# Transformer layers with pooled, differential and latent attention in float32

A Trainium2 kernel in Tile, and a series of changes to it. Each change is traced through the code, then its result is given.

The kernel runs several transformer layers on 512 tokens of width 1024: attention with a pooled branch, differential attention, latent attention and feed-forward parts. Python code first records every instruction in a `Plan`; `order` then picks the recorded ops one by one with a cost model, caps such as 75 slabs of tag "s" and 8 PSUM banks, and the recorded predecessors, and `emit` issues them in that order. Most matrix operands are split into a rounded float32r part and a remainder, so that a product is a few TensorE matmuls accumulated in one PSUM bank. ScalarE makes most rounded copies and the exponentials, VectorE the remainders and reductions, GpSimd some SBUF-only products, and the sync queue most DMAs. `Chain` objects delay parts of a step, and reads and writes of the same tile order the engines.

## The inputs

The reference program's inputs, by name, type and shape:

~~~text
x: float32 [1, 512, 1024]
norm1_g: float32 [1, 1024]
w_in: float32 [1, 1024, 2056]
b_forget: float32 [1, 8]
w_pool: float32 [1, 4, 128, 128]
pool_scale: float32 [1, 512]
w_out: float32 [1, 1024, 1024]
norm2_g: float32 [1, 1024]
w_gate: float32 [1, 1024, 2816]
w_up: float32 [1, 1024, 2816]
w_down: float32 [1, 2816, 1024]
final_g: float32 [1024]
attn_norm_g_2: float32 [2, 1024]
ffn_norm_g_2: float32 [2, 1024]
da_w_qkv_2: float32 [1, 1024, 3072]
da_lam_q1_2: float32 [1, 64]
da_lam_k1_2: float32 [1, 64]
da_lam_q2_2: float32 [1, 64]
da_lam_k2_2: float32 [1, 64]
da_subln_g_2: float32 [1, 128]
da_w_o_2: float32 [1, 1024, 1024]
mla_w_in_2: float32 [1, 1024, 672]
mla_q_norm_g_2: float32 [1, 384]
mla_kv_norm_g_2: float32 [1, 256]
mla_w_uq_2: float32 [1, 384, 1536]
mla_w_ukv_2: float32 [1, 256, 2048]
mla_w_o_2: float32 [1, 1024, 1024]
ffn_w_up_2: float32 [2, 1024, 5632]
ffn_conv_w_2: float32 [2, 3, 5632]
ffn_conv_b_2: float32 [2, 5632]
ffn_w_down_2: float32 [2, 2816, 1024]
final_norm_g_2: float32 [1024]
~~~

## The kernel

This version passes the check below. Parts that the changes do not touch are left out, as marked.

~~~python
import bisect
import heapq
from contextlib import ExitStack
import numpy as np
import concourse.bass as bass
import concourse.tile as tile
from concourse import mybir
from concourse._compat import with_exitstack
F32 = mybir.dt.float32
F32R = mybir.dt.float32r
I32 = mybir.dt.int32
AF = mybir.ActivationFunctionType
ALU = mybir.AluOpType
AX = mybir.AxisListType
PSUM = bass.MemoryType.PSUM
DRAM = bass.MemoryType.DRAM
T = 512
DM = 1024
KD = DM // 128
FF = 2816
NF = FF // 128
PARTS = ((0, 8), (8, 16), (16, 22))
NSLAB = 75
NEG = -1e30
EPS = 1e-6
LAMBDA_INIT = 0.8 - 0.6 * 1.0
STOP = None
WINDOW = 1500
SLACK = 0.05
AHEAD = 1
BOOST = 100
EARLY = 0, 100, 200
NEAR = 200
GCOLS = {}
# ... lines 35 to 44 left out
NG = _gcols()
NA = GCOLS["cw0"][0]
class View:
# ... lines 48 to 50 left out
    @property
    def shape(self):
        return self.dummy.shape
    def __getitem__(self, i):
# ... lines 55 to 59 left out
    def bitcast(self, dt):
        return View(self.buf, self.path + (("bitcast", dt, {}),), self.dummy, self.rows)
    def to_broadcast(self, shape):
        return View(self.buf, self.path + (("to_broadcast", shape, {}),), np.broadcast_to(np.int8(0), shape), self.rows)
    def grid(self, *n):
        ax = "abcd"[:len(n)]
        pat = f"p ({' '.join(ax)} z) -> p {' '.join(ax)} z"
        return View(self.buf, self.path + (("rearrange", pat, dict(zip(ax, n))),),
                    np.broadcast_to(np.int8(0), (self.shape[0], *n, self.shape[1] // int(np.prod(n)))), self.rows)
# ... lines 69 to 73 left out
class Buf:
    def __init__(self, pool, cap, shape, dt, name, tag):
        self.pool, self.cap, self.shape, self.dt, self.name, self.tag = pool, cap, shape, dt, name, tag
        self.psum = cap == "ps"
# ... lines 78 to 81 left out
class Op:
    __slots__ = ("eng", "name", "args", "kw", "n", "prio", "preds", "succs", "bufs", "cost", "ready", "end", "nwait", "hold", "port", "costs")
class Engine:
    def __init__(self, plan, key, real):
# ... lines 86 to 90 left out
class Plan:
    def __init__(self, nc, caps):
# ... lines 93 to 99 left out
        self.either = Engine(self, "EITHER", None)
    def add(self, eng, name, args, kw):
        op = Op()
        op.eng, op.name, op.args, op.kw, op.n = eng, name, args, kw, len(self.ops)
# ... lines 104 to 138 left out
    def price(self, op, outs, ins):
        size = lambda v: int(np.prod(v.shape[1:]))
        o = outs[0]
        aps = [v for v in ins if isinstance(v, View)]
        n = size(o)
        if "dma" in op.name:
            return 0.48
        if op.eng == "PE":
            f = 1 if aps[0].buf.dt == F32R else 4 if op.name == "matmul" else 2
            return max(f * (n * 0.000426 + 0.009), 0.22 if f == 4 else 0.1)
        full = [v for v in aps if size(v) > 1]
        psum = any(v.buf.psum for v in aps)
        if op.eng == "ACT":
            return (0.05 if psum else 0.093) + n / 1200 + 0.093 * (len(aps) - len(full[:1]) + len(outs) - 1)
        if op.eng == "POOL":
            if op.args[-1] == ALU.pow:
                return 0.3 + 0.141 * n
            return 0.144 + n * (0.00103 if op.name == "tensor_scalar" else 0.0021 if op.name == "tensor_tensor" else 0.0033)
        if op.name == "reduce_max":
            n = size(full[0])
        if op.name == "tensor_scalar" and not psum and n > 16:
            return 0.13 + n / 1920
        return 0.066 + n / 960 + (0.06 if op.name == "scalar_tensor_tensor" and n > 16 else 0)
    def order(self):
        ops, N = self.ops, len(self.ops)
        first, last, load, slots = {}, {}, {}, {}
        for c in self.caps:
            load[c] = np.zeros(N + 1, np.int32)
        bufs = {}
# ... lines 168 to 170 left out
        for b in bufs:
            b.first, b.last, b.left, b.since, b.done = b.ops[0].n, b.ops[-1].n, len(b.ops), None, 0.0
            if b.cap in load:
                load[b.cap][b.first:b.last + 1] += 1
        for c, k in self.caps.items():
            assert load[c].max() <= k, (c, load[c].max())
            slots[c] = [0.0] * k
        LAT = {"PE": 0.2, "DVE": 0.15, "ACT": 0.2, "POOL": 0.2, "SP": 0.0}
        SELF = {"PE": 0.0, "DVE": 0.08, "ACT": 0.12, "POOL": 0.1, "SP": 0.0}
        TO_PE = 0.15
        free = dict.fromkeys(self.engines, 0.0)
        port = {"DVE": 0.0, "POOL": 0.0}
        other = {"DVE": "POOL", "POOL": "DVE"}
        avail = {e: [] for e in self.engines}
        held = []
        done = [False] * (N + 1)
        oldest, dma = 0, 0.0
        out = []
        def push(op):
            for e in op.costs:
                bisect.insort(avail[e], (op.prio, op.n, op))
        for op in ops:
            op.nwait, op.ready = len(op.preds), 0.0
            if not op.nwait:
                heapq.heappush(held, (op.hold, op.n, op))
        for _ in range(N):
            while held and held[0][0] < oldest:
                push(heapq.heappop(held)[2])
            best = None
            for e, l in avail.items():
                tf, cand = free[e], None
                if best is not None and tf >= best[0]:
                    continue
                for item in l:
                    op = item[2]
                    t = max(tf, op.ready, port[other[e]] if op.port else 0.0)
                    if cand is not None and t >= cand[0]:
                        continue
                    ok = True
                    if len(op.costs) > 1 and e == "POOL":
                        td = max(free["DVE"], op.ready, port["POOL"] if op.port else 0.0)
                        for other_op in avail["DVE"]:
                            if other_op is item:
                                break
                            if other_op[2].ready <= td:
                                td += other_op[2].costs["DVE"]
                        if td + op.costs["DVE"] <= t + op.costs["POOL"]:
                            continue
                    for b in op.bufs:
                        if b.since is None and b.cap in load:
                            ld = load[b.cap]
                            if not slots[b.cap] or (b.first > oldest and ld[oldest:b.first].max() >= self.caps[b.cap]):
                                ok = False
                                break
                            t = max(t, slots[b.cap][0])
                    if ok and (cand is None or t < cand[0] - SLACK):
                        cand = (t, item)
                        if t <= tf + SLACK:
                            break
                if cand is not None and (best is None or cand[0] < best[0]):
                    best = (*cand, e)
            t, item, e = best
            op = item[2]
            for f in op.costs:
                avail[f].remove(item)
            op.eng, op.cost = e, op.costs[e]
            for b in op.bufs:
                if b.since is None:
                    b.since = oldest
                    if b.cap in load:
                        load[b.cap][oldest:b.first] += 1
                        heapq.heappop(slots[b.cap])
            end = free[e] = t + op.cost
            if op.port:
                port[e] = end
            if "dma" in op.name:
                nb = 4 * max(int(np.prod(v.shape)) for v in op.args[:2])
                dma = max(end + 1.2, dma) + nb / 300e3
                end = dma + 0.6
            op.end = end
# ... lines 251 to 267 left out
    def emit(self):
        real = lambda v: v.real() if isinstance(v, View) else v
        for op in self.order():
            for b in op.bufs:
                if b.real is None:
                    b.real = b.pool.tile(list(b.shape), b.dt, tag=b.tag, name=b.name)
# ... lines 274 to 281 left out
    def __init__(self, a, b):
        self.t = a, b
# ... lines 284 to 287 left out
class Item:
    def __init__(self, fn, chunks=(), cost=0.0, window=WINDOW):
        self.fn, self.chunks, self.cost, self.early, self.window = fn, list(chunks), cost, 0, window
class Chain:
# ... lines 292 to 297 left out
    def step(self):
        if self.st:
            self.st.pop(0)[1]()
            self._book()
    def finish(self):
        while self.st:
            self.st.pop(0)[1]()
class Pair:
    def __init__(self):
        self.hi = self.lo = self.chain = None
    def get(self):
        if self.chain is not None:
            self.chain.finish()
        return self.hi, self.lo
class Acc:
    def __init__(self, kern, total, ts):
        self.k, self.total, self.ts, self.done, self.ps = kern, total, ts, 0, None
    def add(self, wh, wl, h):
        if self.ps is None:
            self.ps = self.k.pj()[:, 0:self.ts.stop - self.ts.start]
# ... lines 318 to 321 left out
class Kern:
    def __init__(self, ctx, tc, D, out):
        self.nc = Plan(tc.nc, {"s": NSLAB, "ps": 8, "ws": 3, "wh": 4, "wl": 4, "sm": 48})
        self.D, self.out = D, out
        pool = lambda name, bufs, **k: ctx.enter_context(tc.tile_pool(name=name, bufs=bufs, **k))
# ... lines 327 to 330 left out
        self.tick, self.queue, self.lows = 0, [], {}
    def buf(self, pool, shape, dt=F32, name=None, tag=None, cap=None):
        self.n += 1
        name = name or f"{pool}{self.n}"
        return Buf(self.pools[pool], cap or pool, shape, dt, name, tag or name).view()
    def S(self, dt=F32):
        return self.buf("s", [128, T], dt, tag="s")
    def R(self):
        return self.S(F32R)
    def pj(self):
        return self.buf("ps", [128, T], tag="ps")
    def sm(self, w=4, dt=F32):
        return self.buf("sm", [128, 4], dt, tag="sm")[:, 0:w]
    def const(self, shape, dt=F32, name=None):
        return self.buf("c", shape, dt, name=name)
    def g(self, name, k=0, n=1, p=128):
        o = GCOLS[name][0] + k
        if o < NA:
            return self.gc[0][0:p, o:o + n]
        return self.gc[1][0:p, o - NA:o - NA + n]
# ... lines 351 to 355 left out
    def lo(self, out, x, hi):
        self.nc.vector.tensor_tensor(out, x, hi.bitcast(F32), ALU.subtract)
    def split(self, x, scale=None, d=1, pre=()):
        p, rows = Pair(), slice(0, x.shape[0])
        def hi():
            p.hi = self.R()[rows]
            kw = {} if scale is None else {"scale": scale}
            self.nc.scalar.activation(p.hi, x, AF.Copy, **kw)
        def lo():
            p.lo = self.R()[rows]
            if scale is None:
                self.lo(p.lo, x, p.hi)
            else:
                self.nc.vector.scalar_tensor_tensor(p.lo, x, scale, p.hi.bitcast(F32), ALU.mult, ALU.subtract)
# ... lines 370 to 384 left out
    def rsqrt(self, src, n, w, eps=None):
        V = self.nc.vector
# ... lines 387 to 393 left out
    def sums(self, *accs):
        ps, n = self.pj(), accs[0].shape[1] // 128
        for j in range(n):
            for q, acc in enumerate(accs):
                self.nc.tensor.matmul(ps[:, j:j + 1], acc[:, j * 128:(j + 1) * 128], self.ones, start=q == 0,
                                      stop=q == len(accs) - 1)
        return ps[:, 0:n]
    def spread(self, col):
        V, mm = self.nc.vector, self.nc.tensor.matmul
        n = col.shape[1]
        hi, lo = self.sm(n, F32R), self.sm(n)
        V.tensor_copy(hi, col)
        V.tensor_tensor(lo, col, hi.bitcast(F32), ALU.subtract)
        ps = self.pj()[:, 0:128 * n]
        for e, c in enumerate((hi.bitcast(F32), lo)):
            d = self.R()[:, 0:128 * n]
            self.nc.either.tensor_tensor(d.grid(n), self.ident.grid(1).to_broadcast([128, n, 128]),
                              c.grid(n).to_broadcast([128, n, 128]), ALU.mult)
            mm(ps, self.ones128, d, start=e == 0, stop=e == 1)
        return ps
    def square_sum(self, acc, x, first, scale=None):
        nc = self.nc
        kw = {} if scale is None else {"scale": scale}
        if first:
            nc.scalar.activation(acc, x, AF.Square, **kw)
        else:
            sq = self.S()
            nc.scalar.activation(sq, x, AF.Square, **kw)
            nc.either.tensor_tensor(acc, acc, sq, ALU.add)
    def w_dma(self, c):
        c.st = self.buf("ws", [128, 1024], tag="ws")
        self.nc.sync.dma_start(c.st[:, :c.w], c.ap)
    def w_hi(self, c):
        if c.keep:
            c.hi = Wide(self.R(), self.R())
            for q in range(0, c.w, 512):
                cs = slice(q, min(q + 512, c.w))
                self.nc.scalar.activation(c.hi[:, cs], c.st[:, cs], AF.Copy)
            return
        c.hi = self.buf("wh", [128, 1024], F32R, tag="wh")
        if c.thin:
            st, both = c.st[:, :c.w].grid(KD), c.hi[:, :2 * c.w].grid(KD, 2)
            self.nc.scalar.activation(both[:, :, 0, :], st, AF.Copy)
            self.nc.vector.tensor_tensor(both[:, :, 1, :], st, both[:, :, 0, :].bitcast(F32), ALU.subtract)
            return
# ... lines 439 to 479 left out
    def wchunks(self, name):
        ap = self.D[name]
        out = [Chunk(ap[i * 128:(i + 1) * 128, :]) for i in range(ap.shape[0] // 128)]
        for c, low in zip(out, self.lows.get(name, ())):
            c.low = low
        return out
# ... lines 486 to 506 left out
            def fn():
                for q in range(lo, hi):
                    c0 = off + q * M
                    a.add(ch.hi[:, c0:c0 + M], ch.lo[:, c0:c0 + M], hs[ks[q]])
                if hi == len(ks):
                    done(a.ps)
# ... lines 513 to 530 left out
    def thin_items(self, ch, hs, done):
        ch.thin = True
        st = {}
        def fn():
            mm = self.nc.tensor.matmul
            ps = st["ps"] = self.pj()
            for k in range(KD):
                w = ch.hi[:, 64 * k:64 * k + 64]
                for q, h in enumerate(hs[k].get()):
                    mm(ps[0:64], w, h, start=k + q == 0, stop=k + q == KD)
        def add():
            a, ps = self.S()[0:32], st["ps"]
            self.nc.scalar.activation(a, ps[32:64], AF.Copy)
# ... lines 544 to 567 left out
    def norm_in(self, st, k, x, g, g_sq=None, near=WINDOW):
        st["h"][k] = self.split(x, g)
        def sq():
            self.nc.window = near
            for name, scale in (("acc", None),) + ((("acc2", g_sq),) if g_sq is not None else ()):
# ... lines 573 to 586 left out
    def attn_steps(self, units, lag=2):
        nc, V = self.nc, self.nc.vector
        N = len(units)
        def logits(u, i):
            w = (i + 1) * 128
            lgs = []
            for qk in u["qk"]:
                lg = self.pj()
                qk(lg, i, w)
                lgs.append(lg)
            return lgs
        def expo(u, i, lgs):
            w = (i + 1) * 128
            E, R = u.setdefault("E", {}), u.setdefault("R", [self.sm(4) for _ in lgs])
            E[i] = []
            for lg, rs in zip(lgs, R):
                nb = self.sm(1)
                p = self.S()
                V.tensor_tensor_reduce(p[:, :w], lg[:, :w], self.masks[u["mask"]][:, T - w:], -1.0, 3e38,
                                       ALU.add, ALU.min, accum_out=nb)
                nc.scalar.activation(p[:, :w], p[:, :w], AF.Exp, bias=nb, scale=-1.0, accum_out=rs[:, i:i + 1])
                E[i].append(p)
        def weights(u, i):
            w = (i + 1) * 128
            P = u["E"].pop(i)
            p, rs = P[0], u["R"][0][:, i:i + 1]
            if len(P) == 2:
                rc = self.sm(1)
                V.reciprocal(rc, u["R"][1][:, i:i + 1])
                V.scalar_tensor_tensor(rc, rc, rs, self.neglam, ALU.mult, ALU.mult)
                V.scalar_tensor_tensor(p[:, :w], P[1][:, :w], rc, p[:, :w], ALU.mult, ALU.add)
            else:
                rc = self.sm(1)
                V.reciprocal(rc, rs)
                u["eng"].tensor_scalar(p[:, :w], p[:, :w], rc, 1.0, ALU.mult, ALU.mult)
            u.setdefault("P", {})[i] = p
        def trans(u, j):
            tp = self.pj()
            for i in range(j, 4):
                nc.tensor.transpose(tp[:, (i - j) * 128:(i - j + 1) * 128], u["P"][i][:, j * 128:(j + 1) * 128], self.ident)
            w = (4 - j) * 128
            ph = self.R()
            nc.scalar.activation(ph[:, :w], tp[:, :w], AF.Copy)
            def lo():
                pl = self.R()
                self.lo(pl[:, :w], tp[:, :w], ph[:, :w])
                u.setdefault("PT", {})[j] = (ph, pl)
            return lo
        def pv(u, j):
            if j == 0:
                u["pv"] = self.pj()
            ph, pl = u["PT"].pop(j)
            w = (4 - j) * 128
            out = u["pv"][:, j * 128:]
            mm = nc.tensor.matmul
            if u["M"] == 64:
                v = u["v"](j)
                mm(out, v, ph[:, :w], start=(j == 0), stop=False)
                mm(out, v, pl[:, :w], start=False, stop=(j == 3))
                return
            vh, vl = u["v"](j)
            mm(out, vh, ph[:, :w], start=(j == 0), stop=False)
            mm(out, vh, pl[:, :w], start=False, stop=False)
            mm(out, vl, ph[:, :w], start=False, stop=(j == 3))
        LT = 4 + lag
        LP = LT + 2
        n_post = len(units[0].get("post", ()))
        steps = []
        for s in range(4 * N + LP + n_post):
            def at(x):
                return (units[x // 4], x % 4) if 0 <= x < 4 * N else None
            def fn(s=s):
                t, p, w, l = at(s - LT), at(s - LP), at(s - lag), at(s)
                lo = trans(*t) if t else None
                if w:
                    weights(*w)
                if p:
                    pv(*p)
                lgs = logits(*l) if l else None
                if l:
                    expo(*l, lgs)
                if lo:
                    lo()
                if p and p[1] == 3:
                    p[0]["done"](p[0]["pv"])
                for q in range(n_post):
                    e = at(s - LP - 1 - q)
                    if e and e[1] == 3:
                        e[0]["post"][q]()
            steps.append(Item(fn, cost=1.0))
        return steps
    def v_pack(self, ps, scale=None):
# ... lines 679 to 695 left out
    def head_out(self, O, h, pv, st):
        e = h % 2
        r, other = slice(64 * e, 64 * e + 64), slice(64 - 64 * e, 128 - 64 * e)
        if e == 0:
            st["b"], st["o"] = self.S(), self.S()
        b, o = st["b"], st["o"]
        self.nc.scalar.activation(b[r], pv[other], AF.Copy)
        self.nc.vector.tensor_tensor(o[r], pv[r], b[r], ALU.add)
        if e == 1:
            O[h // 2] = self.split(o)
# ... lines 706 to 727 left out
    def consts(self):
# ... lines 729 to 740 left out
        V = nc.vector
# ... lines 742 to 750 left out
    def tail_linear(self, wname, O, X, kgroup, defer, on_done, scale=None):
        ch = self.wchunks(wname)
        def done(m):
            def f(ps):
                if scale:
                    self.nc.vector.scalar_tensor_tensor(X[m], X[m], scale(m), ps, ALU.mult, ALU.add)
                else:
                    self.nc.vector.tensor_tensor(X[m], ps, X[m], ALU.add)
                if on_done:
                    on_done(m)
            return f
        return self.tile_items([(ch[m // 2], m % 2 * 512, kgroup, 128, done(m)) for m in range(8)], O, defer=defer)
    def block1(self):
# ... lines 764 to 766 left out
        X = {}
# ... lines 768 to 796 left out
            def f(ps):
                t = self.S()
                if dst is q:
                    V.scalar_tensor_tensor(t, ps, 0.125, st["b"], ALU.mult, ALU.mult)
                else:
                    V.tensor_tensor(t, ps, st["b"], ALU.mult)
                dst[n] = self.pair_q(t, ct[n % 2]) if dst is q else self.pair_k(t, dt[n % 2])
            return f
        def qk_spec(n):
            return [(wq[2 * n], 0, range(KD), 128, qk_done(q, n)), (wq[2 * n + 1], 0, range(KD), 128, qk_done(kk, n))]
# ... lines 807 to 835 left out
        def unit(h):
            n, e = h // 2, h % 2
            def qk(lg, i, w):
                if i == 0:
                    cn["ch"].finish()
                    c, z = cn["c"][h:h + 33:32].bitcast(F32), 64 - 64 * e
                    nc.sync.dma_start(ct[n % 2][e][z + 2:z + 4].bitcast(F32), c)
                    nc.sync.dma_start(dt[n % 2][e][z:z + 2].bitcast(F32), c)
                self.pair_logits(lg, q[n], kk[n], e, i, w)
            def done(pv):
                self.head_out(O, h, pv, hst)
            return {"qk": [qk], "eng": nc.either, "M": 64, "done": done, "mask": 0,
                    "v": lambda j: v[j][h // 4][:, h % 4 * 128:h % 4 * 128 + 128]}
        wu = self.wchunks("w_u")
        wp = self.wchunks("w_pool")[0]
        pooled = {}
        def u_done(gi):
            def f(ps):
                t = self.S()
                V.tensor_tensor(t, ps, st["b"], ALU.mult)
                a, d, W = t, 1, 2 << gi
                while d < W:
                    b = self.S()
                    nc.scalar.activation(b[:, 0:d], a[:, 0:d], AF.Copy)
                    nc.either.tensor_tensor(b[:, d:], a[:, d:], a[:, :T - d], ALU.add)
                    a, d = b, 2 * d
                o = self.S()
                V.scalar_tensor_tensor(o[:, 16:], a[:, 16:], 1.0 / W, t[:, 16:], ALU.mult, ALU.subtract)
                V.tensor_tensor(o[:, 0:16], a[:, 0:16], self.invc[:, gi * 16:gi * 16 + 16], ALU.mult)
                V.tensor_tensor(o[:, 0:16], o[:, 0:16], t[:, 0:16], ALU.subtract)
                pooled[gi] = self.split(o)
# ... lines 867 to 869 left out
            def f(ps):
                O[4 + gi] = self.split(ps, self.g("pscale", gi))
# ... lines 872 to 886 left out
    def ffn(self, X, st, kind, layer, on_x, halves=None):
# ... lines 888 to 909 left out
            def fn(ps):
                t, stages = scaled(ps) if kind == "glu" else conv(ps, f)
                s = self.S()
                tmp[f] = s, Chain(self, [*stages, (0, lambda: nc.scalar.activation(s, t, AF.Silu))])
            return fn
        def u_done(f):
            def fn(ps):
                t, stages = scaled(ps) if kind == "glu" else conv(ps, 22 + f)
                s, ch = tmp.pop(f)
                a = self.S()
                def mul():
                    ch.finish()
                    V.tensor_tensor(a, s, t, ALU.mult)
                A[f] = self.split(a, pre=[*stages, (0, mul)], d=2)
            return fn
        for p, (f0, f1) in enumerate(PARTS):
# ... lines 926 to 934 left out
            if last and halves:
                for c in wdn:
                    c.keep = True
                for e in range(2):
                    ts = slice(T // 2 * e, T // 2 * e + T // 2)
                    items += self.tile_items([(wdn[m], 0, range(f0, f1), 128, halves(X, m, e, ts)) for m in range(8)],
                                             A, defer=2 - 2 * e, ts=ts)
                break
            def done(m, last=last):
                def f(ps):
                    V.tensor_tensor(X[m], ps, X[m], ALU.add)
                    if last:
                        on_x(m)
                return f
            items += self.tile_items([(wdn[m], 0, range(f0, f1), 128, done(m)) for m in range(8)], A, defer=2)
        return items
    def rope_stages(self, ps, C, Sn, half, d=1):
        nc, V = self.nc, self.nc.vector
        s, a = [self.S()[0:ps.shape[0]] for _ in range(2)]
        def mix():
            V.stream_shuffle(s, ps, [(j + half) % (2 * half) if j < 2 * half else j for j in range(32)])
            V.tensor_tensor(a, ps, C(), ALU.mult)
            V.tensor_tensor(s, s, Sn(), ALU.mult)
        def add():
            V.tensor_tensor(a, a, s, ALU.add)
        return a, [(d, mix), (1, add)]
    def rope(self, ps, C, Sn, half):
        a, stages = self.rope_stages(ps, C, Sn, half)
        return self.split(a, pre=stages)
    def pair_q(self, x, c, stages=()):
        rs = slice(0, 64), slice(64, 128)
        t = {"a": [self.R(), self.R()], "c": c}
        copy = lambda out, x: self.nc.gpsimd.tensor_scalar(out, x.bitcast(F32), 1.0, 1.0, ALU.mult, ALU.mult)
        def hi():
            t["h"], t["l"] = self.R(), self.R()
            self.nc.scalar.activation(t["h"], x, AF.Copy)
            for e in range(2):
                self.nc.scalar.activation(c[e][rs[e]], x[rs[e]], AF.Copy)
        def lo():
            self.lo(t["l"], x, t["h"])
            for e in range(2):
                self.nc.scalar.activation(t["a"][e][rs[1 - e]], t["l"][rs[e]].bitcast(F32), AF.Copy)
                copy(t["a"][e][rs[e]], t["h"][rs[e]])
        t["chain"] = Chain(self, [*stages, (0, hi), (1, lo)])
        return t
    def pair_k(self, x, d, stages=()):
        rs = slice(0, 64), slice(64, 128)
        t = {"b": [self.R(), self.R()], "d": d}
        def hi():
            if d[0] is d[1]:
                t["h"] = self.R()
                self.nc.scalar.activation(t["h"], x, AF.Copy)
            for e in range(2):
                for r in rs:
                    self.nc.scalar.activation(t["b"][e][r], x[rs[e]], AF.Copy)
        def lo():
            if d[0] is d[1]:
                self.lo(d[0], x, t["h"])
                return
            for e in range(2):
                self.lo(d[e][rs[e]], x[rs[e]], t["b"][e][rs[e]])
        t["chain"] = Chain(self, [*stages, (0, hi), (1, lo)])
        return t
    def pair_logits(self, lg, q, k, e, i, w):
        q["chain"].finish()
        k["chain"].finish()
        ts = slice(i * 128, (i + 1) * 128)
        self.nc.tensor.matmul(lg[:, :w], q["a"][e][:, ts], k["b"][e][:, :w], start=True, stop=False)
        self.nc.tensor.matmul(lg[:, :w], q["c"][e][:, ts], k["d"][e][:, :w], start=False, stop=True)
    def diff(self, X, st, xd):
        nc, V = self.nc, self.nc.vector
        items, q, kk, v, O, tb, sb = [], {}, {}, {}, {}, {}, {}
        zeroed = []
        def na():
# ... lines 1009 to 1014 left out
            r2 = self.rsqrt(ms, DM, 4)
            col = self.sm()
            V.tensor_tensor(col, r1, r2, ALU.mult)
            st["r1"] = self.const([128, 4], F32, "r1p")
# ... lines 1019 to 1021 left out
            st["colp"] = colp
        def nb():
            ps = self.spread(st["colp"])
            b = self.S()
            nc.scalar.activation(b, ps, AF.Copy)
            tb["Ck"], tb["Sk"] = self.S(), self.S()
            nc.either.tensor_tensor(tb["Ck"], tb["Cq"], b, ALU.mult)
            nc.either.tensor_tensor(tb["Sk"], tb["Sq"], b, ALU.mult)
            nc.either.tensor_scalar(tb["Cq"], tb["Ck"], 0.125, 1.0, ALU.mult, ALU.mult)
            nc.either.tensor_scalar(tb["Sq"], tb["Sk"], 0.125, 1.0, ALU.mult, ALU.mult)
        def tables():
            for n in range(2):
                zeroed.append([self.R(), self.R()])
                for e in range(2):
                    nc.gpsimd.memset(zeroed[n][e][64 - 64 * e:128 - 64 * e].bitcast(F32), 0.0)
            for n, nm in (("Cq", "cos_da"), ("Sq", "sin_da")):
                tb[n] = self.S()
                nc.sync.dma_start(tb[n], self.D[nm])
            t, lam = self.S()[:, 0:128], self.S()[0:1, 0:256]
            nc.sync.dma_start(lam, self.D["lam"])
            V.tensor_tensor(t[0:1], lam[:, 0:128], lam[:, 128:256], ALU.mult)
            r = self.sm()
            V.reduce_sum(r[0:1, 0:1], t[0:1, 0:64], AX.X)
            V.reduce_sum(r[0:1, 1:2], t[0:1, 64:128], AX.X)
            e = self.sm()
            nc.scalar.activation(e[0:1, 0:2], r[0:1, 0:2], AF.Exp)
            V.tensor_tensor(e[0:1, 2:3], e[0:1, 1:2], e[0:1, 0:1], ALU.subtract)
            V.tensor_scalar(e[0:1, 3:4], e[0:1, 2:3], -LAMBDA_INIT, None, ALU.add)
            ps = self.pj()
            nc.tensor.matmul(ps[:, 0:1], self.onesrow, e[0:1, 3:4], start=True, stop=True)
            V.tensor_copy(self.neglam, ps[:, 0:1])
            V.tensor_scalar(self.og, self.g("subln"), 1.0 - LAMBDA_INIT, None, ALU.mult)
# ... lines 1054 to 1056 left out
            def f(ps):
                x, stages = self.rope_stages(ps, lambda: tb["Cq"], lambda: tb["Sq"], 8, 1 if n else 6)
                q[n] = self.pair_q(x, zeroed[n % 2], stages)
            return f
        def k_done(n):
            def f(ps):
                x, stages = self.rope_stages(ps, lambda: tb["Ck"], lambda: tb["Sk"], 8, 1 if n else 4)
                kk[n] = self.pair_k(x, [self.R()] * 2, stages)
            return f
        def qk_spec(n):
            return [(wq[2 * n], 0, range(KD), 128, q_done(n)), (wq[2 * n + 1], 0, range(KD), 128, k_done(n))]
        def v_items(half):
            def done(t, ps):
                v[t, half] = self.split(ps, st["colp"][:, t:t + 1])
            return self.vnat_items(self.wchunks(f"da_v{half}"), st["h"], range(KD), done, by=4 - 2 * half)
        items += self.tile_items(qk_spec(0), st["h"], defer=2, extra={2: [Item(na, cost=2.0)], 4: [Item(nb, cost=2.0)]})
        items += v_items(0)
        def unit(h):
            def sub(c):
                def qk(lg, i, w):
                    self.pair_logits(lg, q[h], kk[h], c, i, w)
                return qk
            def done(pv):
                o = self.S()
                nc.scalar.activation(o, pv, AF.Copy, scale=self.og)
                sq = self.S()
                nc.scalar.activation(sq, pv, AF.Square)
                sb[h] = [o, sq]
# ... lines 1085 to 1088 left out
            def norm():
                o, _, col = sb.pop(h)
                V.tensor_tensor(o, o, self.spread(col), ALU.mult)
                O[h] = self.split(o)
            hs = slice((h % 4) * 128, (h % 4) * 128 + 128)
            return {"qk": [sub(0), sub(1)], "M": 128, "mask": 1, "done": done,
                    "post": [stats, norm],
                    "v": lambda j: [x[:, hs] for x in v[j, h // 4].get()]}
        def reload():
            b1 = self.S()
            nc.scalar.activation(b1, self.spread(st["r1"]), AF.Copy)
            for k in range(KD):
                X[k] = self.S()
                nc.sync.dma_start(X[k], xd[k * 128:(k + 1) * 128, :])
            for k in range(KD):
                nc.either.tensor_tensor(X[k], X[k], b1, ALU.mult)
        w1 = self.tail_linear("da_o0", O, X, range(0, 4), 0, None, lambda m: self.g("final", m))
        qi = {n: self.tile_items(qk_spec(n), st["h"], grain=4) for n in range(1, 8)}
        vi = v_items(1)
        fill = [(0, 3, qi[1]), (0, 7, qi[2]), (0, 11, qi[3]), (0, 15, qi[4]), (0, 20, vi), (0, 19, qi[5]),
                (0, 23, qi[6]), (0, 27, qi[7]), (25, None, [Item(reload, window=NEAR)]), (25, None, w1)]
        us = [unit(h) for h in range(8)]
        items += self.weave(self.attn_steps(us), fill, EARLY[1])
        nst = {"h": {}}
        items += self.tail_linear("da_o1", O, X, range(4, 8), 3,
                                  lambda m: self.norm_in(nst, m, X[m], self.g("ffn0", m)))
        return items, nst
    def mla(self, X, st, xd):
# ... lines 1117 to 1120 left out
        def tables():
            for n, nm in (("C", "cos_mla"), ("S", "sin_mla")):
                tb[n] = self.S()
                nc.sync.dma_start(tb[n], self.D[nm])
# ... lines 1125 to 1127 left out
            def f(ps):
                t = self.S()
                V.tensor_tensor(t, ps, st["b"], ALU.mult)
                kvt[n] = t
                s, first = (stq, n == 0) if n < 3 else (stk, n == 3)
                if first:
                    s["acc"] = self.S()
                self.square_sum(s["acc"], t, first)
# ... lines 1136 to 1160 left out
        wuq, wk = self.wchunks("mla_uq"), self.wchunks("mla_uk")
        def v_items(half):
            def done(t, ps):
                v[t, half] = self.v_pack(ps)
            return self.vnat_items(self.wchunks(f"mla_v{half}"), c, [3, 4], done, by=4 - 2 * half)
        items.append(Item(q_stats))
        items += v_items(0)
        items.append(Item(q_b))
        def pe_done(p):
            def f(ps):
                rp = self.rope(ps, lambda: tb["C"], lambda: tb["S"], 16)
                for h in range(4 * p, 4 * p + 4):
                    Q[h] = Pair()
                    Q[h].hi, Q[h].lo = self.R(), self.R()
                def move():
                    rh, rl = rp.get()
                    for h in range(4 * p, 4 * p + 4):
                        r = slice(32 * (h % 4), 32 * (h % 4) + 32)
                        nc.sync.dma_start(Q[h].hi[64:96].bitcast(F32), rh[r].bitcast(F32))
                        nc.sync.dma_start(Q[h].lo[64:96].bitcast(F32), rl[r].bitcast(F32))
                kn["q", p] = Chain(self, [(6, move)])
            return f
        def qn_done(n):
            def f(ps):
                for e in range(2):
                    nc.scalar.activation(Q[2 * n + e].hi[0:64], ps[64 * e:64 * e + 64], AF.Copy)
                def lo():
                    for e in range(2):
                        self.lo(Q[2 * n + e].lo[0:64], ps[64 * e:64 * e + 64], Q[2 * n + e].hi[0:64])
                Q[2 * n].chain = Q[2 * n + 1].chain = Chain(self, [(1, lo)])
            return f
        def kn_done(n):
            def f(ps):
                pe = kn["pe"].get()
                for e in range(2):
                    p = Pair()
                    p.hi, p.lo = self.R(), self.R()
                    Kr[2 * n + e] = p
                    nc.window = NEAR
                    nc.sync.dma_start(p.hi[64:96].bitcast(F32), pe[0].bitcast(F32))
                    nc.sync.dma_start(p.lo[64:96].bitcast(F32), pe[1].bitcast(F32))
                    nc.window = WINDOW
                    nc.scalar.activation(p.hi[0:64], ps[64 * e:64 * e + 64], AF.Copy)
                def lo():
                    for e in range(2):
                        p = Kr[2 * n + e]
                        self.lo(p.lo[0:64], ps[64 * e:64 * e + 64], p.hi[0:64])
                Kr[2 * n].chain = Kr[2 * n + 1].chain = Chain(self, [(1, lo)])
            return f
        def group(p):
            pe = (wuq[2 * p], 0, [0, 1, 2], 128, pe_done(p))
            n0 = (wuq[2 * p], 384, [0, 1, 2], 128, qn_done(2 * p))
            n1 = (wuq[2 * p + 1], 0, [0, 1, 2], 128, qn_done(2 * p + 1))
            k0 = (wk[p], 0, [3, 4], 128, kn_done(2 * p))
            k1 = (wk[p], 256, [3, 4], 128, kn_done(2 * p + 1))
            return self.tile_items([pe, n0, k0], c), self.tile_items([n1, k1], c)
        def unit(h):
            def qk(lg, i, w):
                mm = nc.tensor.matmul
                ts = slice(i * 128, (i + 1) * 128)
                kn["q", h // 4].finish()
                (qh, ql), (kh, kl) = Q[h].get(), Kr[h].get()
                r = slice(0, 96)
                mm(lg[:, :w], qh[r, ts], kh[r, :w], start=True, stop=False)
                mm(lg[:, :w], qh[r, ts], kl[r, :w], start=False, stop=False)
                mm(lg[:, :w], ql[r, ts], kh[r, :w], start=False, stop=True)
            def done(pv):
                self.head_out(O, h, pv, hst)
            hs = slice(h % 4 * 128, h % 4 * 128 + 128)
            return {"qk": [qk], "eng": nc.either, "M": 64, "mask": 1, "done": done,
                    "v": lambda j: v[j, h // 8][h % 8 // 4][:, hs]}
        gr = {p: group(p) for p in range(4)}
        items += gr[0][0] + gr[0][1]
        def reload():
            for k in range(KD):
                X[k] = self.S()
                nc.sync.dma_start(X[k], xd[k * 128:(k + 1) * 128, :])
        w1 = self.tail_linear("mla_o0", O, X, range(0, 4), 0, None)
        vi = v_items(1)
# ... lines 1240 to 1246 left out
    def finish(self):
        nc, V = self.nc, self.nc.vector
        H = T // 2
        st = {0: {"y": []}, 1: {"y": []}}
        def norm(e, ts):
            s, tail = st[e], e == 1
            V.tensor_tensor(s["sum"], self.sums(s["last"]), s["sum"], ALU.add)
            col = self.rsqrt(s["sum"], DM, 2)
            b = self.S()[:, 0:H]
            if tail:
                d, ps, ps2 = self.S()[:, 0:H], self.pj()[:, 0:H], self.pj()[:, 0:H]
                V.tensor_tensor(d.grid(2), self.ident.grid(1).to_broadcast([128, 2, 128]),
                                col.grid(2).to_broadcast([128, 2, 128]), ALU.mult)
                for p in (ps, ps2):
                    nc.tensor.matmul(p, self.ones.to_broadcast([128, 128]), d, start=True, stop=True)
            else:
                ps2 = self.spread(col)
            nc.scalar.activation(b, ps2, AF.Copy)
            for q, y in enumerate(s["y"]):
                y, by = y.grid(2), (b if q == 1 or not tail else ps).grid(1).to_broadcast([128, 2, H])
                eng = nc.gpsimd if q == 1 else V
                eng.tensor_tensor(y, y, by, ALU.mult)
            for q in (0, 2, 1, 3):
                o = self.out[q * 256:q * 256 + 256, ts].rearrange("(a p) t -> p a t", p=128)
                (nc.scalar if tail and q == 2 else nc.sync).dma_start(o, s["y"][q].grid(2))
        def halves(X, m, e, ts):
            def f(ps):
                s = st[e]
                if m % 2 == 0:
                    s["y"].append(self.S())
                y, sq = s["y"][-1][:, m % 2 * H:m % 2 * H + H], self.S()[:, 0:H]
                V.tensor_tensor(y, ps, X[m][:, ts], ALU.add)
                nc.scalar.activation(sq, y, AF.Square)
                nc.scalar.activation(y, y, AF.Copy, scale=self.g("final2", m))
                if m == 0:
                    s["acc"] = sq
                elif m < KD - 1:
                    nc.gpsimd.tensor_tensor(s["acc"], s["acc"], sq, ALU.add)
                else:
                    s["last"] = sq
                if m == KD - 2:
                    s["sum"] = self.sm(2)
                    V.tensor_copy(s["sum"], self.sums(s["acc"]))
                if m == KD - 1 and e == 0:
                    norm(e, ts)
            return f
        return halves, [Item(lambda: norm(1, slice(H, T)))]
    def dump(self, X):
        def f():
            for k in range(KD):
                self.nc.sync.dma_start(self.out[k * 128:(k + 1) * 128, :], X[k])
# ... lines 1298 to 1340 left out
def _pack(w, m=128):
    import numpy as np
    K, M = w.shape
# ... lines 1344 to 1348 left out
def _pack_nat(w):
    import numpy as np
    K, M = w.shape
    return np.ascontiguousarray(w.reshape(K // 256, 2, 128, M).transpose(0, 2, 1, 3).reshape(K // 256 * 128, 2 * M))
def _cols(v):
    return v.reshape(-1, 128).T
def _layout(I):
    import numpy as np
    f = np.float32
    A = {}
# ... lines 1359 to 1423 left out
    def rope_tab(rot, period):
# ... lines 1425 to 1431 left out
        return np.tile(C, (128 // period, 1)), np.tile(Sn, (128 // period, 1))
# ... lines 1433 to 1435 left out
def kernel(**inputs):
# ... lines 1437 to 1442 left out
    for name, a in arrays.items():
        feed["in_" + name] = a
        D[name] = nc.dram_tensor("in_" + name, a.shape, mybir.dt.from_np(a.dtype), kind="ExternalInput").ap()
    out = nc.dram_tensor("out_T", (DM, T), F32, kind="ExternalOutput").ap()
# ... lines 1447 to 1451 left out
~~~

## The check

Each version is built for the chip and then run in the instruction-level simulator with its race detector on. The run must end, and the outputs must be finite and agree with the reference within bounds. A version can fail by a data race (a PSUM bank conflict among them), a semaphore race, a deadlock, NaN or inf, wrong values, a read of memory that it has not written, or a refusal by the build. The simulator fills memory that was never written with NaN and refuses most reads of bytes that still belong to an earlier tile. Tile gives a tile its slot at its first write; tiles of one tag take their slots in the order in which the code first writes them, while other ready work may be reordered; a deadlock over slots is found when the kernel is built.

## Change 1, to the kernel above

~~~diff
--- before.py
+++ after.py
@@ -610,13 +610,12 @@
             w = (i + 1) * 128
             P = u["E"].pop(i)
             p, rs = P[0], u["R"][0][:, i:i + 1]
+            rc = self.sm(1)
             if len(P) == 2:
-                rc = self.sm(1)
                 V.reciprocal(rc, u["R"][1][:, i:i + 1])
                 V.scalar_tensor_tensor(rc, rc, rs, self.neglam, ALU.mult, ALU.mult)
                 V.scalar_tensor_tensor(p[:, :w], P[1][:, :w], rc, p[:, :w], ALU.mult, ALU.add)
             else:
-                rc = self.sm(1)
                 V.reciprocal(rc, rs)
                 u["eng"].tensor_scalar(p[:, :w], p[:, :w], rc, 1.0, ALU.mult, ALU.mult)
             u.setdefault("P", {})[i] = p
@@ -844,7 +843,7 @@
                 self.pair_logits(lg, q[n], kk[n], e, i, w)
             def done(pv):
                 self.head_out(O, h, pv, hst)
-            return {"qk": [qk], "eng": nc.either, "M": 64, "done": done, "mask": 0,
+            return {"qk": [qk], "eng": V, "M": 64, "done": done, "mask": 0,
                     "v": lambda j: v[j][h // 4][:, h % 4 * 128:h % 4 * 128 + 128]}
         wu = self.wchunks("w_u")
         wp = self.wchunks("w_pool")[0]
~~~

The change allocates `rc` once ahead of the branch in `weights` and names the Vector engine, in place of `nc.either`, for the softmax scaling in the units of `block1`. Two things are to be checked: whether `rc` is written by `V.reciprocal` before any read on both branches, and whether the scaling of `p` on `V` stays ordered between the `Exp` activation and the transposes.

`rc = self.sm(1)` only makes a buffer record; no instruction touches it there. In the two-softmax arm `V.reciprocal(rc, u["R"][1][:, i:i + 1])` writes its one column, and the two `V.scalar_tensor_tensor` calls that read it are recorded later. In the other arm `V.reciprocal(rc, rs)` writes it and `u["eng"].tensor_scalar` reads it next. A call takes one arm and makes one `sm` buffer, so every read follows a write and the count against the cap of 48 is unchanged.

`expo` writes `p[:, :w]` with the `Exp` activation. The scaling reads and rewrites those columns in place, and `trans` reads `u["P"][i]`. Block 3 of unit k is weighted at step 4k + 3 + lag, and the unit's first transposes come at 4k + 4 + lag, since `LT = 4 + lag`. The chain of write, rewrite and read runs through one slab, whichever engine scales it.

`V` is one of the two engines that `nc.either` already offered for the same SBUF operands. No buffer's first or last use moves, so the slab count stays as it was.

Verdict: it passes the check.

Result: the version passed the check.

## Change 2, to the kernel above

~~~diff
--- before.py
+++ after.py
@@ -981,16 +981,10 @@
         rs = slice(0, 64), slice(64, 128)
         t = {"b": [self.R(), self.R()], "d": d}
         def hi():
-            if d[0] is d[1]:
-                t["h"] = self.R()
-                self.nc.scalar.activation(t["h"], x, AF.Copy)
             for e in range(2):
                 for r in rs:
                     self.nc.scalar.activation(t["b"][e][r], x[rs[e]], AF.Copy)
         def lo():
-            if d[0] is d[1]:
-                self.lo(d[0], x, t["h"])
-                return
             for e in range(2):
                 self.lo(d[e][rs[e]], x[rs[e]], t["b"][e][rs[e]])
         t["chain"] = Chain(self, [*stages, (0, hi), (1, lo)])
~~~

The change removes from `pair_k` the special path for a shared `d`, so every caller splits through the two half-height subtractions. Two things are to be checked: whether the two writes `d[e][rs[e]]` together fill all rows of the shared buffer before `pair_logits` reads it, and whether `t["b"][e][rs[e]]` holds the rounded copy of exactly the rows `x[rs[e]]`.

`k_done` passes `[self.R()] * 2`, so `d[0]` and `d[1]` are one view of 128 rows. With `rs = slice(0, 64), slice(64, 128)`, e = 0 writes rows 0 to 63 and e = 1 writes rows 64 to 127, each over all 512 columns. `pair_logits` calls `k["chain"].finish()` before its matmuls, and `lo` is the last stage of that chain. The matmul with `k["d"][e]` takes all 128 rows, half of them against the zeroed half of `q["c"][e]`, where a NaN would survive the product. No row is left unwritten.

In `hi` the inner loop copies `x[rs[e]]` into both halves `r` of `t["b"][e]`. The half at `rs[e]` therefore holds the rounded copy of rows `x[rs[e]]`, and `hi` stands before `lo` in the chain. The subtraction gives x minus its rounded value row by row, the remainder that the matmul wants.

Both inputs of each subtraction start at row 64e, hence in one quadrant. `pair_logits` uses only `"b"` and `"d"`, so nothing misses `t["h"]`, and each key of `diff` needs one slab fewer.

Verdict: it passes the check.

Result: the version passed the check.

## Change 3, to the kernel above

~~~diff
--- before.py
+++ after.py
@@ -407,7 +407,7 @@
         ps = self.pj()[:, 0:128 * n]
         for e, c in enumerate((hi.bitcast(F32), lo)):
             d = self.R()[:, 0:128 * n]
-            self.nc.either.tensor_tensor(d.grid(n), self.ident.grid(1).to_broadcast([128, n, 128]),
+            (V if e == 0 else self.nc.gpsimd).tensor_tensor(d.grid(n), self.ident.grid(1).to_broadcast([128, n, 128]),
                               c.grid(n).to_broadcast([128, n, 128]), ALU.mult)
             mm(ps, self.ones128, d, start=e == 0, stop=e == 1)
         return ps
@@ -419,7 +419,7 @@
         else:
             sq = self.S()
             nc.scalar.activation(sq, x, AF.Square, **kw)
-            nc.either.tensor_tensor(acc, acc, sq, ALU.add)
+            nc.gpsimd.tensor_tensor(acc, acc, sq, ALU.add)
     def w_dma(self, c):
         c.st = self.buf("ws", [128, 1024], tag="ws")
         self.nc.sync.dma_start(c.st[:, :c.w], c.ap)
~~~

The change replaces `nc.either` with fixed engines: Vector then GpSimd for the two products in `spread`, and GpSimd for the accumulation in `square_sum`. Two things are to be checked: whether every operand of the operations given to `nc.gpsimd` lies in SBUF, and whether each matmul into `ps` is ordered after the write of its own `d`, whichever engine made it.

In `spread` the second product writes `d`, a slab from `self.R()`, and reads `self.ident` and `lo`, a buffer from `self.sm(n)`. In `square_sum` the addition reads and writes `acc` and reads `sq`, made by `self.S()`. The input `x` is read only by `nc.scalar.activation`. The PSUM page of the Trainium skill bars GpSimd from PSUM, and none of these operands is there. `nc.either` already let `order` give these same operands to POOL, priced in `op.costs`.

Each pass of the loop takes a fresh `d`, writes it whole with one product, and then records `mm(ps, self.ones128, d, start=e == 0, stop=e == 1)`. The matmul reads the buffer that the product writes, so the read after write holds between TensorE and either engine.

Both matmuls write the same `ps`, with the starting one recorded first. GpSimd may finish its `d` before Vector does, but the second matmul still follows the first into that bank. Operands and buffer lives are unchanged, so only the engine of each product differs.

Verdict: it passes the check.

Result: the version passed the check.

## Change 4, on top of change 2

~~~diff
--- before.py
+++ after.py
@@ -207,15 +207,6 @@
                     if cand is not None and t >= cand[0]:
                         continue
                     ok = True
-                    if len(op.costs) > 1 and e == "POOL":
-                        td = max(free["DVE"], op.ready, port["POOL"] if op.port else 0.0)
-                        for other_op in avail["DVE"]:
-                            if other_op is item:
-                                break
-                            if other_op[2].ready <= td:
-                                td += other_op[2].costs["DVE"]
-                        if td + op.costs["DVE"] <= t + op.costs["POOL"]:
-                            continue
                     for b in op.bufs:
                         if b.since is None and b.cap in load:
                             ld = load[b.cap]
@@ -231,9 +222,7 @@
                     best = (*cand, e)
             t, item, e = best
             op = item[2]
-            for f in op.costs:
-                avail[f].remove(item)
-            op.eng, op.cost = e, op.costs[e]
+            avail[e].remove(item)
             for b in op.bufs:
                 if b.since is None:
                     b.since = oldest
@@ -407,7 +396,7 @@
         ps = self.pj()[:, 0:128 * n]
         for e, c in enumerate((hi.bitcast(F32), lo)):
             d = self.R()[:, 0:128 * n]
-            self.nc.either.tensor_tensor(d.grid(n), self.ident.grid(1).to_broadcast([128, n, 128]),
+            (V if e == 0 else self.nc.gpsimd).tensor_tensor(d.grid(n), self.ident.grid(1).to_broadcast([128, n, 128]),
                               c.grid(n).to_broadcast([128, n, 128]), ALU.mult)
             mm(ps, self.ones128, d, start=e == 0, stop=e == 1)
         return ps
@@ -419,7 +408,7 @@
         else:
             sq = self.S()
             nc.scalar.activation(sq, x, AF.Square, **kw)
-            nc.either.tensor_tensor(acc, acc, sq, ALU.add)
+            nc.gpsimd.tensor_tensor(acc, acc, sq, ALU.add)
     def w_dma(self, c):
         c.st = self.buf("ws", [128, 1024], tag="ws")
         self.nc.sync.dma_start(c.st[:, :c.w], c.ap)
@@ -610,13 +599,12 @@
             w = (i + 1) * 128
             P = u["E"].pop(i)
             p, rs = P[0], u["R"][0][:, i:i + 1]
+            rc = self.sm(1)
             if len(P) == 2:
-                rc = self.sm(1)
                 V.reciprocal(rc, u["R"][1][:, i:i + 1])
                 V.scalar_tensor_tensor(rc, rc, rs, self.neglam, ALU.mult, ALU.mult)
                 V.scalar_tensor_tensor(p[:, :w], P[1][:, :w], rc, p[:, :w], ALU.mult, ALU.add)
             else:
-                rc = self.sm(1)
                 V.reciprocal(rc, rs)
                 u["eng"].tensor_scalar(p[:, :w], p[:, :w], rc, 1.0, ALU.mult, ALU.mult)
             u.setdefault("P", {})[i] = p
@@ -844,7 +832,7 @@
                 self.pair_logits(lg, q[n], kk[n], e, i, w)
             def done(pv):
                 self.head_out(O, h, pv, hst)
-            return {"qk": [qk], "eng": nc.either, "M": 64, "done": done, "mask": 0,
+            return {"qk": [qk], "eng": V, "M": 64, "done": done, "mask": 0,
                     "v": lambda j: v[j][h // 4][:, h % 4 * 128:h % 4 * 128 + 128]}
         wu = self.wchunks("w_u")
         wp = self.wchunks("w_pool")[0]
@@ -1019,10 +1007,10 @@
             b = self.S()
             nc.scalar.activation(b, ps, AF.Copy)
             tb["Ck"], tb["Sk"] = self.S(), self.S()
-            nc.either.tensor_tensor(tb["Ck"], tb["Cq"], b, ALU.mult)
-            nc.either.tensor_tensor(tb["Sk"], tb["Sq"], b, ALU.mult)
-            nc.either.tensor_scalar(tb["Cq"], tb["Ck"], 0.125, 1.0, ALU.mult, ALU.mult)
-            nc.either.tensor_scalar(tb["Sq"], tb["Sk"], 0.125, 1.0, ALU.mult, ALU.mult)
+            nc.gpsimd.tensor_tensor(tb["Ck"], tb["Cq"], b, ALU.mult)
+            nc.gpsimd.tensor_tensor(tb["Sk"], tb["Sq"], b, ALU.mult)
+            nc.gpsimd.tensor_scalar(tb["Cq"], tb["Ck"], 0.125, 1.0, ALU.mult, ALU.mult)
+            nc.gpsimd.tensor_scalar(tb["Sq"], tb["Sk"], 0.125, 1.0, ALU.mult, ALU.mult)
         def tables():
             for n in range(2):
                 zeroed.append([self.R(), self.R()])
@@ -1095,7 +1083,7 @@
                 X[k] = self.S()
                 nc.sync.dma_start(X[k], xd[k * 128:(k + 1) * 128, :])
             for k in range(KD):
-                nc.either.tensor_tensor(X[k], X[k], b1, ALU.mult)
+                nc.gpsimd.tensor_tensor(X[k], X[k], b1, ALU.mult)
         w1 = self.tail_linear("da_o0", O, X, range(0, 4), 0, None, lambda m: self.g("final", m))
         qi = {n: self.tile_items(qk_spec(n), st["h"], grain=4) for n in range(1, 8)}
         vi = v_items(1)
@@ -1221,7 +1209,7 @@
             def done(pv):
                 self.head_out(O, h, pv, hst)
             hs = slice(h % 4 * 128, h % 4 * 128 + 128)
-            return {"qk": [qk], "eng": nc.either, "M": 64, "mask": 1, "done": done,
+            return {"qk": [qk], "eng": nc.gpsimd, "M": 64, "mask": 1, "done": done,
                     "v": lambda j: v[j, h // 8][h % 8 // 4][:, hs]}
         gr = {p: group(p) for p in range(4)}
         items += gr[0][0] + gr[0][1]
~~~

The change removes the engine choice from `order`, taking a chosen item only out of `avail[e]`, and names fixed engines at many former `nc.either` sites. Two things are to be checked: whether every op reaching `order` has one engine in `op.costs`, with `op.eng` and `op.cost` already set, and whether all operands of the operations moved to `nc.gpsimd` lie in SBUF.

`push` inserts an op into `avail[e]` for every `e` in `op.costs`. An op recorded through `nc.either` has two entries there, as the deleted comparison of `op.costs["DVE"]` with `op.costs["POOL"]` shows. One such site is still in `u_done`: `nc.either.tensor_tensor(b[:, d:], a[:, d:], a[:, :T - d], ALU.add)`. `avail[e].remove(item)` clears one list, so the other list offers the op again and it is placed twice. The operands moved to `nc.gpsimd` are slabs, `sm` buffers and constants, all in SBUF.

`op.nwait` starts at `len(op.preds)`, one count per predecessor, and an op placed twice spends two. In `u_done` Vector writes columns `16:` of `o` and then columns `0:16`, and both writes read the slab of the last add. The add's second count can stand in for the first of these writes before it is placed, so the split that reads `o` is emitted ahead of that write. A tile dependence reaches back only to writes already emitted. The unwritten columns still belong to the slot's earlier tile, and the read is refused.

Each extra pick also uses one of the N in `range(N)`, dropping ops from the program's end, which lies after this read.

Verdict: it reads memory that it has not written, or goes out of bounds.

Result: the version read memory that it had not written, or went out of bounds.

~~~text
RuntimeError: Attempt to read data for sbuf tensor s446_1532 (id: 341) accessed memory that's potentially conflicting with
  - s418_1333 (line 262, id: 295)
~~~

## Change 5, to the kernel above

This one passes the check and is taken as given; some later changes start from it.

~~~diff
--- before.py
+++ after.py
@@ -606,20 +606,20 @@
                                        ALU.add, ALU.min, accum_out=nb)
                 nc.scalar.activation(p[:, :w], p[:, :w], AF.Exp, bias=nb, scale=-1.0, accum_out=rs[:, i:i + 1])
                 E[i].append(p)
-        def weights(u, i):
-            w = (i + 1) * 128
-            P = u["E"].pop(i)
-            p, rs = P[0], u["R"][0][:, i:i + 1]
-            if len(P) == 2:
-                rc = self.sm(1)
-                V.reciprocal(rc, u["R"][1][:, i:i + 1])
-                V.scalar_tensor_tensor(rc, rc, rs, self.neglam, ALU.mult, ALU.mult)
-                V.scalar_tensor_tensor(p[:, :w], P[1][:, :w], rc, p[:, :w], ALU.mult, ALU.add)
-            else:
-                rc = self.sm(1)
-                V.reciprocal(rc, rs)
-                u["eng"].tensor_scalar(p[:, :w], p[:, :w], rc, 1.0, ALU.mult, ALU.mult)
-            u.setdefault("P", {})[i] = p
+        def weights(u):
+            rc, R = self.sm(4), u["R"]
+            V.reciprocal(rc, R[-1])
+            if len(R) == 2:
+                V.scalar_tensor_tensor(rc, R[0], self.neglam, rc, ALU.mult, ALU.mult)
+            for i in range(4):
+                w = (i + 1) * 128
+                P = u["E"].pop(i)
+                p, r = P[0], rc[:, i:i + 1]
+                if len(P) == 2:
+                    V.scalar_tensor_tensor(p[:, :w], P[1][:, :w], r, p[:, :w], ALU.mult, ALU.add)
+                else:
+                    u["eng"].tensor_scalar(p[:, :w], p[:, :w], r, 1.0, ALU.mult, ALU.mult)
+                u.setdefault("P", {})[i] = p
         def trans(u, j):
             tp = self.pj()
             for i in range(j, 4):
@@ -658,8 +658,8 @@
             def fn(s=s):
                 t, p, w, l = at(s - LT), at(s - LP), at(s - lag), at(s)
                 lo = trans(*t) if t else None
-                if w:
-                    weights(*w)
+                if w and w[1] == 3:
+                    weights(w[0])
                 if p:
                     pv(*p)
                 lgs = logits(*l) if l else None
@@ -1168,44 +1168,43 @@
         items.append(Item(q_b))
         def pe_done(p):
             def f(ps):
-                rp = self.rope(ps, lambda: tb["C"], lambda: tb["S"], 16)
-                for h in range(4 * p, 4 * p + 4):
+                kn["q", p] = self.rope(ps, lambda: tb["C"], lambda: tb["S"], 16)
+            return f
+        def two_heads(ps, p, q, d, then=None):
+            nc.scalar.activation(p.hi, ps, AF.Copy)
+            def lo():
+                self.lo(p.lo, ps, p.hi)
+                for a, b in ((q.hi, p.hi), (q.lo, p.lo)):
+                    nc.gpsimd.tensor_scalar(a[0:64], b[64:128].bitcast(F32), 1.0, 1.0, ALU.mult, ALU.mult)
+                if then:
+                    then()
+            return Chain(self, [(d, lo)])
+        def qn_done(n):
+            def f(ps):
+                for h in (2 * n, 2 * n + 1):
                     Q[h] = Pair()
                     Q[h].hi, Q[h].lo = self.R(), self.R()
                 def move():
-                    rh, rl = rp.get()
-                    for h in range(4 * p, 4 * p + 4):
+                    rh, rl = kn["q", n // 2].get()
+                    for h in (2 * n, 2 * n + 1):
                         r = slice(32 * (h % 4), 32 * (h % 4) + 32)
                         nc.sync.dma_start(Q[h].hi[64:96].bitcast(F32), rh[r].bitcast(F32))
                         nc.sync.dma_start(Q[h].lo[64:96].bitcast(F32), rl[r].bitcast(F32))
-                kn["q", p] = Chain(self, [(6, move)])
-            return f
-        def qn_done(n):
-            def f(ps):
-                for e in range(2):
-                    nc.scalar.activation(Q[2 * n + e].hi[0:64], ps[64 * e:64 * e + 64], AF.Copy)
-                def lo():
-                    for e in range(2):
-                        self.lo(Q[2 * n + e].lo[0:64], ps[64 * e:64 * e + 64], Q[2 * n + e].hi[0:64])
-                Q[2 * n].chain = Q[2 * n + 1].chain = Chain(self, [(1, lo)])
+                Q[2 * n].chain = Q[2 * n + 1].chain = two_heads(ps, Q[2 * n], Q[2 * n + 1], 1, move)
             return f
         def kn_done(n):
             def f(ps):
                 pe = kn["pe"].get()
                 for e in range(2):
-                    p = Pair()
+                    p = Kr[2 * n + e] = Pair()
                     p.hi, p.lo = self.R(), self.R()
-                    Kr[2 * n + e] = p
+                def move():
                     nc.window = NEAR
-                    nc.sync.dma_start(p.hi[64:96].bitcast(F32), pe[0].bitcast(F32))
-                    nc.sync.dma_start(p.lo[64:96].bitcast(F32), pe[1].bitcast(F32))
+                    for e in range(2):
+                        nc.sync.dma_start(Kr[2 * n + e].hi[64:96].bitcast(F32), pe[0].bitcast(F32))
+                        nc.sync.dma_start(Kr[2 * n + e].lo[64:96].bitcast(F32), pe[1].bitcast(F32))
                     nc.window = WINDOW
-                    nc.scalar.activation(p.hi[0:64], ps[64 * e:64 * e + 64], AF.Copy)
-                def lo():
-                    for e in range(2):
-                        p = Kr[2 * n + e]
-                        self.lo(p.lo[0:64], ps[64 * e:64 * e + 64], p.hi[0:64])
-                Kr[2 * n].chain = Kr[2 * n + 1].chain = Chain(self, [(1, lo)])
+                Kr[2 * n].chain = Kr[2 * n + 1].chain = two_heads(ps, Kr[2 * n], Kr[2 * n + 1], 1, move)
             return f
         def group(p):
             pe = (wuq[2 * p], 0, [0, 1, 2], 128, pe_done(p))
@@ -1218,7 +1217,6 @@
             def qk(lg, i, w):
                 mm = nc.tensor.matmul
                 ts = slice(i * 128, (i + 1) * 128)
-                kn["q", h // 4].finish()
                 (qh, ql), (kh, kl) = Q[h].get(), Kr[h].get()
                 r = slice(0, 96)
                 mm(lg[:, :w], qh[r, ts], kh[r, :w], start=True, stop=False)
~~~

## Change 6, on top of change 5

~~~diff
--- before.py
+++ after.py
@@ -149,7 +149,7 @@
         full = [v for v in aps if size(v) > 1]
         psum = any(v.buf.psum for v in aps)
         if op.eng == "ACT":
-            return (0.05 if psum else 0.093) + n / 1200 + 0.093 * (len(aps) - len(full[:1]) + len(outs) - 1)
+            return (0.080 if psum else 0.123) + n / 1200 + 0.093 * (len(aps) - len(full[:1]) + len(outs) - 1)
         if op.eng == "POOL":
             if op.args[-1] == ALU.pow:
                 return 0.3 + 0.141 * n
@@ -158,7 +158,7 @@
             n = size(full[0])
         if op.name == "tensor_scalar" and not psum and n > 16:
             return 0.13 + n / 1920
-        return 0.066 + n / 960 + (0.06 if op.name == "scalar_tensor_tensor" and n > 16 else 0)
+        return 0.096 + n / 960 + (0.06 if op.name == "scalar_tensor_tensor" and n > 16 else 0)
     def order(self):
         ops, N = self.ops, len(self.ops)
         first, last, load, slots = {}, {}, {}, {}
@@ -175,7 +175,7 @@
         for c, k in self.caps.items():
             assert load[c].max() <= k, (c, load[c].max())
             slots[c] = [0.0] * k
-        LAT = {"PE": 0.2, "DVE": 0.15, "ACT": 0.2, "POOL": 0.2, "SP": 0.0}
+        LAT = {"PE": 0.30, "DVE": 0.25, "ACT": 0.30, "POOL": 0.30, "SP": 0.10}
         SELF = {"PE": 0.0, "DVE": 0.08, "ACT": 0.12, "POOL": 0.1, "SP": 0.0}
         TO_PE = 0.15
         free = dict.fromkeys(self.engines, 0.0)
~~~

The change raises the fixed costs for ScalarE and VectorE in `price` and the cross-engine latencies in `LAT`. Two things are to be checked: whether `order` still places each op after all its `preds` whatever the constants, and whether the resulting order of first writes always leaves a free slot within `caps` for each buffer, so that no slot wait is circular.

`op.nwait` is set to `len(op.preds)`, and an op enters `held` at the start only if that is zero. `held` is emptied by comparing `op.hold` with `oldest`, which are positions and not times. The edited numbers enter through costs and ready times, and so through `t` and `td`, which rank candidates and choose between the two engines of an `nc.either` op. No constant is compared with a count of predecessors, so every op still comes after its `preds`.

For each cap, `load` holds the number of buffers live at every recorded position, and the assert bounds it: 75 for "s", 8 for "ps", 3 for "ws". A buffer started early must find `ld[oldest:b.first].max()` below the cap and then adds one over that range, so `load` never exceeds the cap. At position `oldest` the test `b.first > oldest` is false. All buffers holding an entry are counted there together with the new one, so an entry is free for it.

The oldest op can therefore always go. The emitted list is one in which each first write finds a slot, and following it never closes a circle. Other times choose only among such lists.

Verdict: it passes the check.

Result: the version passed the check.

## Change 7, on top of change 5

~~~diff
--- before.py
+++ after.py
@@ -1168,7 +1168,17 @@
         items.append(Item(q_b))
         def pe_done(p):
             def f(ps):
-                kn["q", p] = self.rope(ps, lambda: tb["C"], lambda: tb["S"], 16)
+                rp = self.rope(ps, lambda: tb["C"], lambda: tb["S"], 16)
+                for h in range(4 * p, 4 * p + 4):
+                    Q[h] = Pair()
+                    Q[h].hi, Q[h].lo = self.R(), self.R()
+                def move():
+                    rh, rl = rp.get()
+                    for h in range(4 * p, 4 * p + 4):
+                        r = slice(32 * (h % 4), 32 * (h % 4) + 32)
+                        nc.sync.dma_start(Q[h].hi[64:96].bitcast(F32), rh[r].bitcast(F32))
+                        nc.sync.dma_start(Q[h].lo[64:96].bitcast(F32), rl[r].bitcast(F32))
+                kn["q", p] = Chain(self, [(10, move)])
             return f
         def two_heads(ps, p, q, d, then=None):
             nc.scalar.activation(p.hi, ps, AF.Copy)
@@ -1181,16 +1191,7 @@
             return Chain(self, [(d, lo)])
         def qn_done(n):
             def f(ps):
-                for h in (2 * n, 2 * n + 1):
-                    Q[h] = Pair()
-                    Q[h].hi, Q[h].lo = self.R(), self.R()
-                def move():
-                    rh, rl = kn["q", n // 2].get()
-                    for h in (2 * n, 2 * n + 1):
-                        r = slice(32 * (h % 4), 32 * (h % 4) + 32)
-                        nc.sync.dma_start(Q[h].hi[64:96].bitcast(F32), rh[r].bitcast(F32))
-                        nc.sync.dma_start(Q[h].lo[64:96].bitcast(F32), rl[r].bitcast(F32))
-                Q[2 * n].chain = Q[2 * n + 1].chain = two_heads(ps, Q[2 * n], Q[2 * n + 1], 1, move)
+                Q[2 * n].chain = Q[2 * n + 1].chain = two_heads(ps, Q[2 * n], Q[2 * n + 1], 1)
             return f
         def kn_done(n):
             def f(ps):
@@ -1217,6 +1218,7 @@
             def qk(lg, i, w):
                 mm = nc.tensor.matmul
                 ts = slice(i * 128, (i + 1) * 128)
+                kn["q", h // 4].finish()
                 (qh, ql), (kh, kl) = Q[h].get(), Kr[h].get()
                 r = slice(0, 96)
                 mm(lg[:, :w], qh[r, ts], kh[r, :w], start=True, stop=False)
~~~

The change returns the creation of `Q[h]` and the rope DMAs to `pe_done`, in a chain with delay 10, while `qn_done` keeps `two_heads`. Two things are to be checked: whether `move` is recorded after the full-height writes and GpSimd copies of `two_heads` for all four heads, and whether `kn["q", h // 4].finish()` before `Q[h].get()` in `qk` preserves that order.

In `two_heads`, `nc.scalar.activation(p.hi, ps, AF.Copy)` and `self.lo(p.lo, ps, p.hi)` write all 128 rows of the even head's buffers, and the GpSimd copies read rows 64:128. Rows 64:96 are also where `move` puts the rope rows, so `move` has to come after all of these. It is now the only stage of `kn["q", p]`, ten ticks after `pe_done`, for four heads at once, and `qn_done` passes no `then`. Heads 4p + 2 and 4p + 3 come from `n1`, which `group` returns in a second list apart from `pe`. Nothing makes `move` wait for it.

In `qk`, `kn["q", h // 4].finish()` stands before `Q[h].get()`. Head 4p thus forces the DMAs of all four heads, and a split still open is finished only afterwards.

A full-height write recorded after the DMA is also executed after it. Rows 64:96 of the even head then hold projected rows of the odd head instead of rope rows. If the DMA into `p.hi` falls after its `activation` but before the copies, the copy of `p.hi` gives rope rows to the odd head's rows 0:32. Every row is written and every access is ordered, so the matmuls over `slice(0, 96)` sum finite but wrong products.

Verdict: it gives wrong values.

Result: the version gave wrong values.

~~~text
output 0 (1, 512, 1024): relative error 2.118e-01 (under 2e-2 is asked for); farthest at (0, 273, 320): 7.917196273803711 for -39.81332015991211
~~~

## Change 8, on top of change 6

~~~diff
--- before.py
+++ after.py
@@ -981,16 +981,10 @@
         rs = slice(0, 64), slice(64, 128)
         t = {"b": [self.R(), self.R()], "d": d}
         def hi():
-            if d[0] is d[1]:
-                t["h"] = self.R()
-                self.nc.scalar.activation(t["h"], x, AF.Copy)
             for e in range(2):
                 for r in rs:
                     self.nc.scalar.activation(t["b"][e][r], x[rs[e]], AF.Copy)
         def lo():
-            if d[0] is d[1]:
-                self.lo(d[0], x, t["h"])
-                return
             for e in range(2):
                 self.lo(d[e][rs[e]], x[rs[e]], t["b"][e][rs[e]])
         t["chain"] = Chain(self, [*stages, (0, hi), (1, lo)])
@@ -1025,10 +1019,10 @@
             b = self.S()
             nc.scalar.activation(b, ps, AF.Copy)
             tb["Ck"], tb["Sk"] = self.S(), self.S()
-            nc.either.tensor_tensor(tb["Ck"], tb["Cq"], b, ALU.mult)
-            nc.either.tensor_tensor(tb["Sk"], tb["Sq"], b, ALU.mult)
-            nc.either.tensor_scalar(tb["Cq"], tb["Ck"], 0.125, 1.0, ALU.mult, ALU.mult)
-            nc.either.tensor_scalar(tb["Sq"], tb["Sk"], 0.125, 1.0, ALU.mult, ALU.mult)
+            nc.gpsimd.tensor_tensor(tb["Ck"], tb["Cq"], b, ALU.mult)
+            nc.gpsimd.tensor_tensor(tb["Sk"], tb["Sq"], b, ALU.mult)
+            nc.gpsimd.tensor_scalar(tb["Cq"], tb["Ck"], 0.125, 1.0, ALU.mult, ALU.mult)
+            nc.gpsimd.tensor_scalar(tb["Sq"], tb["Sk"], 0.125, 1.0, ALU.mult, ALU.mult)
         def tables():
             for n in range(2):
                 zeroed.append([self.R(), self.R()])
~~~

The change drops the shared-`d` path from `pair_k` and gives the four rope-table products in `nb` to GpSimd. Two things are to be checked: whether the two half-height writes fill every row of the shared `d` before `pair_logits` reads it, and whether `tb["Cq"]` and `tb["Sq"]` are rewritten only after `tb["Ck"]` and `tb["Sk"]` are formed, and before `mix` reads them.

For a key of `diff`, `d` is `[self.R()] * 2`, one slab under two names. `lo` writes `d[0][rs[0]]`, rows 0 to 63, and `d[1][rs[1]]`, rows 64 to 127, 128 rows in all. `t["b"][e][rs[e]]` is the rounded copy of the same rows of `x`, made by `hi` earlier in the chain. `pair_logits` finishes that chain before the matmul reads `k["d"][e]`, so no unwritten row meets the zeroed half of `q["c"][e]`.

In `nb`, `tb["Ck"]` is formed from `tb["Cq"]` and `b`, and the later `tensor_scalar` rewrites `tb["Cq"]` from `tb["Ck"]`. That rewrite reads the first product's output, so it cannot start before the product that read the old `tb["Cq"]` has finished; `tb["Sq"]` and `tb["Sk"]` follow the same pattern. `mix` fetches the tables through `C()` and `Sn()` and reads those same slabs, and `nb` keeps its place among the items, so the recorded write stays ahead of the read.

`b` is copied out of PSUM by `nc.scalar.activation`, so the four GpSimd operations see only SBUF. Each key of `diff` also drops the slab `t["h"]`, so slab demand does not rise.

Verdict: it passes the check.

Result: the version passed the check.
